# A change to a kernel

A Trainium2 kernel in raw Bass. Each change is traced through the code before it is run; then its result is given, and at the end why.

## The inputs

From the reference program:

~~~python
D_MODEL = 1024
BATCH = 1
SEQ = 256
DEPTH = 1
MEM_LEN = 256
EPS = 1e-6
LRU_WIDTH = 512
LRU_BLOCKS = 8
LRU_BLOCK = LRU_WIDTH // LRU_BLOCKS
CONV_WIDTH = 4
LRU_C = 8.0
MLA_HEADS = 8
QK_NOPE = 64
QK_ROPE = 32
QK_HEAD = QK_NOPE + QK_ROPE
V_DIM = 64
Q_LORA = 256
KV_LORA = 128
MLA_WIDTH = MLA_HEADS * V_DIM
ROPE_THETA = 10000.0
Q_BLOCK = 128
MIX_WIDTH = LRU_WIDTH + MLA_WIDTH
OFF_Y = LRU_WIDTH
OFF_CQ = 2 * LRU_WIDTH
OFF_CKV = OFF_CQ + Q_LORA
OFF_KR = OFF_CKV + KV_LORA
IN_COLS = OFF_KR + QK_ROPE
MEM_HEADS = 4
MEM_HEAD_DIM = 128
MEM_WIDTH = MEM_HEADS * MEM_HEAD_DIM
D_FF = 2816
FFN_CONV = 3
DEPTH_2 = 2
HEAD_DIM = 64
N_ATTN_HEADS = D_MODEL // HEAD_DIM
N_DIFF_HEADS = N_ATTN_HEADS // 4
DIL_GROUPS = ((128, 1), (512, 4), (2048, 16))
HEADS_PER_DIL = (N_ATTN_HEADS - N_DIFF_HEADS) // len(DIL_GROUPS)
N_DIL_HEADS = HEADS_PER_DIL * len(DIL_GROUPS)
DIL_WIDTH = N_DIL_HEADS * HEAD_DIM
DIFF_QK_DIM = HEAD_DIM // 2
DIFF_V_WIDTH = N_DIFF_HEADS * HEAD_DIM
def setup_inputs(seed=0):
    out = dict(first_inputs(seed))
    for name, value in second_inputs(seed + 1).items():
        if name != "x":
            out[name + "_2"] = value
    return out
def setup_inputs(seed=0):
    import zlib
    import numpy as np
    out = dict(_drawn_inputs(seed))
    spreads = {}
    factors = {'lru_b_a': 8.0,
     'lru_b_i': 8.0,
     'mem_attn_norm': 6.776,
     'mem_norm': 3.802,
     'mem_q_norm': 3.429,
     'mem_k_norm': 3.421,
     'ffn_conv_b': 3.707,
     'attn_norm_2': 2.848,
     'dil_q_gain_2': 8.0,
     'dil_k_gain_2': 8.0,
     'diff_q_gain_2': 8.0,
     'diff_k_gain_2': 5.434,
     'diff_lambda_q2_2': 6.539,
     'diff_lambda_k2_2': 2.824,
     'diff_out_gain_2': 24.886,
     'hgrn_norm_2': 33.785,
     'hgrn_out_gain_2': 109.476,
     'ffn_norm_2': 8.0,
     'moe_norm_2': 7.232}
    for name, (base, spread) in spreads.items():
        noise = np.random.default_rng([zlib.crc32(name.encode()), seed]).standard_normal(out[name].shape)
        drawn = base * np.exp(spread * noise) if base else spread * noise
        out[name] = __import__('jax').numpy.asarray(drawn.astype(out[name].dtype))
    for name, factor in factors.items():
        out[name] = (out[name] * factor).astype(out[name].dtype)
    return out
~~~

## The kernel

This version passes the check below. Parts that the changes do not touch are left out, as marked.

~~~python
import math
import numpy as np
import concourse.bass as bass
from concourse import mybir
F32 = mybir.dt.float32
I32 = mybir.dt.int32
U32 = mybir.dt.uint32
ALU = mybir.AluOpType
ACT = mybir.ActivationFunctionType
AX = mybir.AxisListType.X
P = 128
S = 256
WORK = 13312
TT = S // P
D = 1024
KD = D // P
EPS = 1e-6
# ... lines 18 to 24 stand in the diff
Q_LORA, KV_LORA, ROPE = 256, 128, 32
HEADS, NOPE, QK, VD = 8, 64, 96, 64
TAIL = Q_LORA + KV_LORA + ROPE
D_FF = 2816
# ... lines 29 to 33 left out
NE, FE = 8, 3584
ECH = FE // HALF
E_UNITS = 6 * ECH
# ... lines 37 to 39 left out
    at, out = 0, {}
# ... lines 41 to 44 left out
CONST, N_CONST = offsets([("ident", P), ("ones", P), ("inv_freq", ROPE // 2), ("reset", S),
# ... lines 46 to 61 left out
UNITS_AT, N_FIXED = offsets([("w_in_x", 2), ("w_in_tail", 2), ("w_in_y", 2), ("w_mem_kv", 4), ("w_uq", 1), ("w_ukv", 1), ("w_out", 4),
# ... lines 63 to 65 left out
N_UNITS = N_FIXED + NE * E_UNITS
FIRST_RAW = N_FIXED % RAW
assert E_UNITS % RAW == 0 and E_UNITS % SPLIT == 0
EXPERT_ORDER = []
for _c in range(ECH + 1):
    if _c < ECH:
        EXPERT_ORDER += [("gate", _c, 0), ("gate", _c, 1), ("up", _c, 0), ("up", _c, 1)]
    if _c > 0:
        EXPERT_ORDER += [("down", _c - 1, 0), ("down", _c - 1, 1)]
UNIT_OF = {u: j for j, u in enumerate(EXPERT_ORDER)}
NARROW_ORDER = []
for _c in range(ECH + 1):
    if _c < ECH:
        NARROW_ORDER += [("gate", _c, 0), ("up", _c, 0), ("gate", _c, 1), ("up", _c, 1)]
    if _c > 0:
        NARROW_ORDER += [("down", _c - 1, 0), ("down", _c - 1, 1)]
# ... lines 82 to 95 stand in the diff
M = 64
TURN = (0, 1, 2, 6, 3, 7, 4, 5)
OVER = 2 * NE
DIL_SLOPES = [2.0 ** (-8.0 * (h + 1) / 16) for h in range(16)]
NORMS = ["attn_norm", "mem_norm", "mem_attn_norm", "ffn_norm", "attn_norm_2", "ffn_norm_2", "hgrn_norm_2", "moe_norm_2"]
def build(nc, units_d, consts_d, cols_d, rows_d, lru_w_d, x_d, mem_d, pos_d, out_d):
    def sb(name, shape, dt=F32):
# ... lines 103 to 115 stand in the diff
    rows = sb("rows", [N_ROWS])
    pos = sb("pos", [TT], I32)
# ... lines 118 to 124 stand in the diff
    consts_r = nc.alloc_sbuf_tensor_at("consts_r", [P, N_CONST], F32R, offset=consts_at)
    ps = nc.alloc_psum_tensor("ps", [P, 8, HALF], F32)
    taken = [0]
    def tiny(n):
        taken[0] += n
        assert taken[0] <= 416
        return small[:, taken[0] - n:taken[0]]
    def area(at, *shape, of=None):
        n = int(np.prod(shape))
        assert at + n <= WORK
        v = (work if of is None else of)[:, at:at + n]
        if len(shape) == 2:
            v = v.rearrange("p (a b) -> p a b", a=shape[0])
# ... lines 138 to 143 stand in the diff
        return cols[:, COLS[name] + c:COLS[name] + c + n]
    def row(name, n):
        return rows[:, ROWS[name]:ROWS[name] + n]
# ... lines 147 to 149 left out
    SHARED = {
        "oT_hi": dict(mla=4, mem=2, attn=4, hgrn=4), "hid_hi": dict(ffn=FT, ffn2=FT), "hid": dict(ffn=FT, ffn2=FT, narrow=0),
# ... lines 152 to 154 left out
        "oT_ps": dict(mla=2, mem=2, attn=4, hgrn=4, narrow=0), "oT": dict(mla=4, mem=2, attn=4, hgrn=4),
# ... lines 156 to 158 left out
        "gu": dict(ffn=FT, ffn2=FT, narrow=0), "in_copied": dict(lru=8, mem=6), "in_read": dict(attn=12, hgrn=14),
        "first": dict(ffn=FT, ffn2=FT, narrow=0), "summed": dict(ffn=FT, ffn2=FT), "gated": dict(lru=1, hgrn=2), "product": dict(lru=2, ffn=FT, ffn2=FT),
        "in": dict(lru=8, mem=8, attn=16, hgrn=24), "gated_sigmoid": dict(ffn=FT, ffn2=FT, narrow=0), "gated_read": dict(ffn=FT, ffn2=FT),
# ... lines 162 to 168 left out
    def sem(name):
        shared = place.get(name, (name, 0))[0]
        if shared not in sems:
            sems[shared] = nc.alloc_semaphore(shared)
        return sems[shared]
    def reached(name, value):
        return sem(name), value + place.get(name, (name, 0))[1]
    def tile_of(name, i):
        return reached(name, 3 * (i // TT) + 2 + i % TT)
    raw_loaded = [sem(f"raw_loaded{i}") for i in range(RAW)] + [sem(name) for name in ("lru_w_loaded", "mem_loaded",)]
# ... lines 179 to 198 left out
    dist_at = CONST["dist"]
# ... lines 200 to 205 left out
    xn_flat = xn[:].rearrange("p t d -> p (t d)")
# ... lines 207 to 237 left out
    parts = [area(2048 * i, TT, D, of=work_r) for i in range(2)]
    before_b, ones_b = [work_b[:, 25600 + P * i:25600 + P * (i + 1)] for i in range(2)]
    sel_b = work_b[:, 25856:25856 + TT * NE].rearrange("p (t e) -> p t e", t=TT)
# ... lines 241 to 247 stand in the diff
    Gw = junk[:, 0:256].rearrange("p (t s) -> p t s", t=TT)
    slot, slot1, slot64 = const("slot", P), const("slot1", P), const("slot64", P)
    ey, yl = area(4608, HALF), area(5120, HALF)
# ... lines 251 to 313 left out
    dec = tiny(32)
    attn_ms, attn_std = junk[:, 128:208], junk[:, 208:288]
    rh, rl = sb("rh", [KD * NE], F32R), sb("rl", [KD * NE], F32R)
# ... lines 317 to 333 stand in the diff
    narrow_row_and_gate = junk[:, 478:482]
    over = sb("over", [1], I32)
    xsel = rcmp[1][:, 0:TT * NE].rearrange("p (t e) -> p t e", t=TT)
# ... lines 337 to 339 left out
    def narrow_after(g, c):
        return E_UNITS * g + (4 if c == 0 else 6 * c + 2)
    def group_of(g):
# ... lines 343 to 362 stand in the diff
    @block.tensor
    def _(pe):
        newest = [0]
        def unit(n):
            pe.wait_ge(sem("hi_made"), n + 1)
            newest[0] = n
            return wh[:, n % SPLIT, :], wl[:, n % SPLIT, :]
        def rest_made():
            pe.wait_ge(sem("lo_made"), newest[0] + 1)
# ... lines 372 to 1148 left out
        def group(g):
            wide, h, first_s, narrow_s = group_of(g)
            def wide_unit(what):
                j = UNIT_OF[what]
                pe.wait_ge(sem("hi_made"), N_FIXED + E_UNITS * h + j + 1)
                s = (N_FIXED + j) % SPLIT
                return by_k((wh[:, s, :], wl[:, s, :]), 4 if what[0] != "down" else 2, HALF if what[0] != "down" else D)
            def wide_rest(what):
                return lambda: pe.wait_ge(sem("lo_made"), N_FIXED + E_UNITS * h + UNIT_OF[what] + 1)
# ... lines 1158 to 1276 left out
        def expert(p, i):
# ... lines 1278 to 1283 left out
            def rest_of(what):
                return lambda: pe.wait_ge(sem("lo_made"), of(E_UNITS, N_FIXED + UNIT_OF[what] + 1))
            def unit_of(what):
                j = UNIT_OF[what]
                pe.wait_ge(sem("hi_made"), of(E_UNITS, N_FIXED + j + 1))
# ... lines 1289 to 1291 left out
            def down(d, half):
# ... lines 1293 to 1354 left out
        with nc.tensor.If(nc.tensor.value_load(over[0:1, 0:1], min_val=0, max_val=1)):
# ... lines 1356 to 1362 left out
    def _(sp_):
        sp_.dma_start(cols[:], cols_d).then_inc(sem("cols_loaded"), 16)
        for t in range(TT):
            sp_.dma_start(x[:, t, :], x_d[:, t, :]).then_inc(sem(f"x{t}_loaded"), 16)
        early = CONST["reset"]
# ... lines 1368 to 1374 stand in the diff
                sp_.wait_ge(sem("lo_made"), n - RAW + 1)
            load(n, n, units_d[n])
            if n == 2:
                sp_.dma_start(consts[:, early:CONST["dist"]], consts_d[:, early:CONST["dist"]]).then_inc(sem("consts_loaded"), 16)
            if n == 3:
                sp_.dma_start(lru_w[:], lru_w_d).then_inc(sem("lru_w_loaded"), 16)
            if n == RAW - 1:
# ... lines 1382 to 1392 stand in the diff
                sp_.wait_ge(*reached("narrow_gu", g * E_UNITS + NARROW_OF[what] + 1))
# ... lines 1394 to 1428 stand in the diff
        made = [0]
        def hi_to(m):
            for n in range(made[0], m):
# ... lines 1432 to 1438 stand in the diff
            src = mem if name == "mem_norm" else x
            if 0 in tiles:
                if name == "attn_norm":
                    pass
                elif name == "mem_norm":
                    act.wait_ge(*reached("mem_loaded", 16))
                elif name not in SCALED_LATER:
# ... lines 1446 to 1481 left out
        def scales(n):
            act.wait_ge(*reached("scale_ps", n))
            A(scale_row, ps[:, 4, 0:S], ACT.Copy).then_inc(sem("scale_row"), 1)
# ... lines 1485 to 1487 left out
        def attention(stage, between={}):
            heads, a = ATT_HEADS[stage], att[stage]
            n = len(heads)
            for i in range(n + 1):
                if i < n:
# ... lines 1493 to 1495 left out
                    for t in range(TT):
                        A(a["p"][i % 3][:, t * S:(t + 1) * S], ps[:, i % 2, t * S:(t + 1) * S], ACT.Exp,
                          bias=a["nmax"][:, 2 * i + t:2 * i + t + 1], scale=(a["scale"][:, t, i:i + 1] if a["scale"] is not None else 1.0),
                          accum_out=a["sum"][:, 2 * i + t:2 * i + t + 1]).then_inc(sem(stage + "_att_probs"), 1)
                j = i - 1
                if j >= 0:
# ... lines 1502 to 1506 left out
                    A(a["pT"][j % 2], ps[:, 2, :], ACT.Copy).then_inc(sem(stage + "_att_probsT"), 1)
                if i in between:
                    between[i]()
        def oT_high(stage, groups, gain=1.0):
# ... lines 1511 to 1518 left out
        def lru_in_copied(j):
            act.wait_ge(*reached("lru_in", j + 1))
            dst, b = (xrp[:, j, 3:3 + S], 4 + j) if j < LC else (yg[:, j - LC, :], j - LC + 2)
            A(dst, ps[:, b, 0:S], ACT.Copy).then_inc(sem("lru_in_copied"), 1)
        def mem_copied(j):
            act.wait_ge(*tile_of("mem_in", j))
            A((ek, ev, eq)[j // 2][:, j % 2, :], ps[:, 4 + j % 4, :], ACT.Copy).then_inc(sem("mem_in_copied"), 1)
# ... lines 1526 to 1535 left out
        for t in range(TT):
            act.wait_ge(*tile_of("tail", t))
            A(tail[:, t, :], ps[:, t, 0:TAIL], ACT.Copy).then_inc(sem("tail_copied"), 1)
# ... lines 1539 to 1561 left out
        A(z, z, ACT.Sigmoid, scale=2.0 * math.sqrt(2.0 / math.pi) * 0.044715).then_inc(sem("gelu_sig"), 1)
# ... lines 1563 to 1588 left out
        for t in range(TT):
            for h in range(2):
                act.wait_ge(*reached("mla_q", 2 * t + h + 1))
                A(mq[:, t * HEADS + 4 * h:t * HEADS + 4 * h + 4, :],
                  ps[:, 2 * t + h, 0:384].rearrange("p (a b) -> p a b", a=4), ACT.Copy).then_inc(sem("mla_q_copied"), 1)
# ... lines 1594 to 1599 left out
        for t in range(TT):
            for h in range(2):
# ... lines 1602 to 1604 left out
                A(mv[:, t, h * 256:(h + 1) * 256].rearrange("p (a b) -> p a b", a=4), kv[:, :, NOPE:NOPE + VD],
                  ACT.Copy).then_inc(sem("mla_kv_copied"), 1)
# ... lines 1607 to 1622 left out
        A(hTh[:, 0:LC, :], th[0][:], ACT.Copy).then_inc(sem("lru_hi"), 1)
# ... lines 1624 to 1645 left out
        def mem_query(u):
            act.wait_ge(*reached("mem_in", 7 + u))
            A(eq[:, :, S * u:S * (u + 1)], ps[:, 4 + u, :].rearrange("p (t c) -> p t c", t=TT),
              ACT.Copy).then_inc(sem("mem_in_copied"), 1)
# ... lines 1650 to 1653 left out
        def mem_exponentials(i):
# ... lines 1655 to 1658 left out
            for t in range(TT):
                A(a["p"][i % 3][:, t * S:(t + 1) * S], ps[:, i % 2, t * S:(t + 1) * S], ACT.Exp,
                  bias=a["nmax"][:, 2 * i + t:2 * i + t + 1], scale=mem_scale(i)[:, t:t + 1],
                  accum_out=a["sum"][:, 2 * i + t:2 * i + t + 1]).then_inc(sem("mem_att_probs"), 1)
        def mem_probsT(i):
# ... lines 1664 to 1666 left out
            A(att["mem"]["pT"][i % 2], ps[:, 2, :], ACT.Copy).then_inc(sem("mem_att_probsT"), 1)
        def mem_oT_high(g):
            act.wait_ge(*reached("mem_oT_ps", g + 1))
            A(hTh[:, 2 * g:2 * g + 2, :], ps[:, MEM_OT[g], :].rearrange("p (a b) -> p a b", a=2),
              ACT.Copy).then_inc(sem("mem_oT_hi"), 1)
# ... lines 1672 to 1694 left out
        for f in range(FT + 2):
            if f < FT:
                act.wait_ge(*reached("ffn_gu", f + 1))
                b = 2 * (f % 2)
                A(gu[f % 2], ps[:, b:b + 2, 0:S], ACT.Copy).then_inc(sem("ffn_first"), 1)
# ... lines 1700 to 1712 left out
            if f >= 2:
                j = f - 2
                act.wait_ge(*reached("ffn_product", j + 1))
                A(hidh[:, j, :], sg[j % 4], ACT.Copy).then_inc(sem("ffn_hid_hi"), 1)
        hi_to(UNITS_AT["attn_w_in"] + 2)
        norm("attn_norm_2", UNITS_AT["attn_w_in"] + 3)
        at = UNITS_AT["attn_w_in"]
# ... lines 1720 to 1746 left out
        def turned(j):
# ... lines 1748 to 1750 left out
            A(apT[j % 2][:], ps[:, PT_BANK, 0:DIST_W], ACT.Copy).then_inc(sem("dil_att_probsT"), 1)
        def attn_oT_high(n):
            act.wait_ge(*reached("attn_oT_ps", n + 1))
            A(oTh[n], ps[:, QT_BANK, :].rearrange("p (a b) -> p a b", a=2), ACT.Copy).then_inc(sem("attn_oT_hi"), 1)
# ... lines 1755 to 1842 left out
        for f in range(FT + 2):
            if f < FT:
                b = 2 * (f % 2)
                act.wait_ge(*reached("ffn2_gu", f + 1))
                A(gu2[f % 4], ps[:, b:b + 2, 0:S], ACT.Copy).then_inc(sem("ffn2_first"), 1)
# ... lines 1848 to 1851 left out
            if 1 <= f <= FT:
                j = f - 1
                act.wait_ge(*reached("ffn2_product", j + 1))
                A(hidh[:, j, :], sg[j % 4], ACT.Copy).then_inc(sem("ffn2_hid_hi"), 1)
        hi_to(UNITS_AT["hgrn_w_in"] + 2)
        A(rh[:], col("moe_w_router_2", 0, KD * NE), ACT.Copy).then_inc(sem("router_hi"), 1)
# ... lines 1858 to 1861 left out
        at = UNITS_AT["hgrn_w_in"]
# ... lines 1863 to 1871 left out
        def values(half, t):
            act.wait_ge(*reached("hgrn_in", (9, 21)[half] + t))
            A(gv[half][:, t, :], ps[:, t, :], ACT.Copy).then_inc(sem("hgrn_in_read"), 1)
# ... lines 1875 to 1897 left out
        def keys_turned(half, b):
# ... lines 1899 to 1901 left out
            A(kstT[:, 2 * b:2 * b + 2, :], ps[:, 5 - b, :].rearrange("p (a c) -> p a c", a=2),
              ACT.Copy).then_inc(sem("hgrn_keysT_copied"), 1)
# ... lines 1904 to 1914 left out
        def out_turned(half, b):
            act.wait_ge(*reached("hgrn_oT_ps", 2 * half + b + 1))
# ... lines 1917 to 1984 left out
        for h in range(2):
            cs = slice(h * HALF, (h + 1) * HALF)
            for t in range(TT):
                A(parts[0][:, t, cs], x[:, t, cs], ACT.Copy, scale=token_scale[:, t:t + 1]).then_inc(sem("tokens_part"), 1)
# ... lines 1989 to 1995 left out
        def group(g):
            wide, h, first_s, narrow_s = group_of(g)
            wide_next = g + 1 < NG and GROUPS[g + 1][0] is not None
            def hi(j, g=g):
                n = STREAM_AT[g, 0, EXPERT_ORDER[j]]
                act.wait_ge(*raw_of(n))
                act.wait_ge(sem("unit_used"), E_UNITS * group_of(g)[1] + j + 1)
                A(wh[:, (N_FIXED + j) % SPLIT, :], raw_at(n), ACT.Copy).then_inc(sem("hi_made"), 1)
            def wide_silu(c):
                act.wait_ge(sem("unit_used"), E_UNITS * h + UNIT_OF["gate", c, 1] + 1 + SPLIT)
                act.wait_ge(sem("hidden"), ECH * h + c + 2)
                A(esg, ps[:, 0, :], ACT.Silu).then_inc(sem("gate_silu"), 1)
            def hidden_high(c):
                act.wait_ge(sem("hidden_transposed"), ECH * h + c + 1)
                A(ehh[c % 2][:], ps[:, 2, :].rearrange("p (a b) -> p a b", a=4), ACT.Copy).then_inc(sem("hidden_hi"), 1)
            def narrow_read(c):
# ... lines 2012 to 2014 left out
                A(ey, ps[:, 3, :], ACT.Copy).then_inc(sem("narrow_first"), 1)
# ... lines 2016 to 2019 left out
            for c in range(ECH):
# ... lines 2021 to 2034 left out
                if c == 3:
# ... lines 2036 to 2038 left out
                    A(both_rows_and_gates[:, o], ps[:, 2, o], ACT.Copy).then_inc(sem("bank7_free"), 2)
                if wide:
                    hidden_high(c)
                if wide and c == ECH - 1:
                    act.wait_ge(sem("unit_used"), E_UNITS * (h + 1) + SPLIT)
# ... lines 2044 to 2060 left out
            act.wait_ge(*reached("narrow_gu", E_UNITS * (g + 1)))
            A(yl, ps[:, 7, :], ACT.Copy, scale=narrow_row_and_gate[:, 3:4]).then_inc(sem("y_scaled"), 2)
        def over_experts():
            with nc.scalar.Fori(0, NE) as p:
                for i in range(2):
                    expert(p, i)
        def expert(p, i):
# ... lines 2068 to 2070 left out
                return p * (2 * m) + (NE * m + i * m + n)
            def bank7(k):
                return p * 6 + (6 * NG + k)
            def hi(j):
# ... lines 2075 to 2081 stand in the diff
            for q, (what, c, half) in enumerate(EXPERT_ORDER):
                if what == "up" and half == 1:
                    act.wait_ge(sem("unit_used"), of(E_UNITS, q + 1 + SPLIT))
                    act.wait_ge(sem("hidden"), of(ECH, c + 2))
                    A(esg, ps[:, 2 * (c % 2), :], ACT.Silu).then_inc(sem("gate_silu"), 1)
                if what == "down" and c == ECH - 2 and half == 0:
                    act.wait_ge(sem("bank7_full"), bank7(5 + i))
                    act.wait_ge(sem("out_written"), every(16, 16 * TT))
                    A(slot_row_and_gate, ps[:, 7, 0:4], ACT.Copy).then_inc(sem("bank7_free"), 1)
                if q == E_UNITS - 1:
                    act.wait_ge(sem("bank7_free"), bank7(5 + i))
                    act.wait_ge(sem("unit_used"), of(E_UNITS, E_UNITS + SPLIT))
                    for h in range(2):
                        A(y[:, h * HALF:(h + 1) * HALF], ps[:, 4 + h, :], ACT.Copy,
                          scale=slot_row_and_gate[:, 3:4]).then_inc(sem("y_scaled"), 1)
                if what == "down" and c == ECH - 2 and half == 0:
                    hidden_high(ECH - 1)
                if what == "down" and c == ECH - 1 and half == 0 and i == 1:
                    for r in range(4):
                        tokens_high(r, bank7(7 + r), width=S)
                hi(q + SPLIT)
                if what == "gate" and half == 1 and c > 0:
# ... lines 2104 to 2109 left out
        with nc.scalar.If(nc.scalar.value_load(over[0:1, 0:1], min_val=0, max_val=1)):
            for r in range(4):
                tokens_high(r, NG * 6 + 1 + r, width=S)
# ... lines 2113 to 2119 stand in the diff
        G_ = nc.gpsimd
        G_.memset(junk[:], 1.0).then_inc(sem("idle_columns"), 1)
        pool.wait_ge(*reached("mla_kv", 4))
        pool.dma_start(consts[:, CONST["dist"]:], consts_d[:, CONST["dist"]:]).then_inc(sem("dist_loaded"), 16)
        pool.wait_ge(*reached("hgrn_oT_ps", 4))
        pool.wait_ge(sem("consts_loaded"), 16)
        G_.tensor_copy(before_b, const("before", P)).then_inc(sem("masks"), 1)
# ... lines 2127 to 2151 left out
        for g, (wide, narrow) in enumerate(GROUPS):
# ... lines 2153 to 2157 left out
        with nc.gpsimd.If(nc.gpsimd.value_load(over[0:1, 0:1], min_val=0, max_val=1)):
            for e in range(NE, NE + OVER):
                add_rows(e, TT + e, 6 * NG + (e - NE) // 2 * 6 + 5 + e % 2)
            pool.wait_ge(sem("out_written"), 16 * (TT + NE + OVER))
    @block.vector
    def _(dve):
        V = nc.vector
# ... lines 2165 to 2169 left out
        def settle():
            step(V.tensor_copy(lam4[:, 7:8], ones[:, 0:1]))
        made = [0]
# ... lines 2173 to 2179 stand in the diff
            for g in range(groups):
                dve.wait_ge(*reached(stage + "_oT_hi", g + 1))
                V.scalar_tensor_tensor(out=hTl[:, 2 * g:2 * g + 2, :], in0=ps[:, g, :].rearrange("p (a b) -> p a b", a=2),
                                       scalar=gain, in1=hTh[:, 2 * g:2 * g + 2, :].bitcast(F32), op0=ALU.mult,
                                       op1=ALU.subtract).then_inc(sem(stage + "_oT"), 1)
        def tile_mean(name, t):
            i = NORM_OF[name]
            dve.wait_ge(*reached("norm_ssq", 2 * i + t + 1))
            V.tensor_scalar(msum[:, 2 * i + t:2 * i + t + 1], ssq[:, 2 * i + t:2 * i + t + 1], 1.0 / D, EPS, ALU.mult,
                            ALU.add).then_inc(sem("norm_ms"), 1)
        def tile_rows(name, t):
# ... lines 2191 to 2193 left out
            V.tensor_scalar(xn[:, t, :], x[:, t, :], rstd[:, 2 * i + t:2 * i + t + 1], None, ALU.mult).then_inc(sem("norm_xn"), 1)
# ... lines 2195 to 2301 left out
        step(V.scalar_tensor_tensor(out=sp["p"], in0=sp["p"], scalar=1.0, in1=sp["s"], op0=ALU.add, op1=ALU.mult))
        step(V.tensor_scalar(sp["c"], sp["c"], 0.0, -8.0, ALU.max, ALU.mult))
        V.scalar_tensor_tensor(out=sp["out"], in0=sp["p"], scalar=-16.0, in1=sp["c"], op0=ALU.mult,
                               op1=ALU.add).then_inc(sem("softplus"), 1)
# ... lines 2306 to 2365 left out
        V.scalar_tensor_tensor(out=z, in0=z, scalar=1.0 / 0.044715, in1=yg[:], op0=ALU.add,
                               op1=ALU.mult).then_inc(sem("gelu_z"), 1)
# ... lines 2368 to 2578 left out
        at = UNITS_AT["attn_w_in"]
# ... lines 2580 to 2600 left out
        def biased(i):
            _, _, _, dist, slope, n = score_of(i)
# ... lines 2603 to 2789 left out
        at = UNITS_AT["hgrn_w_in"]
# ... lines 2791 to 2982 left out
        V.scalar_tensor_tensor(out=tmp, in0=before_in, scalar=1.0, in1=sel, op0=ALU.add, op1=ALU.mult)
        step(V.scalar_tensor_tensor(out=load_of, in0=total, scalar=1.0, in1=const("others", NE), op0=ALU.add, op1=ALU.mult))
# ... lines 2985 to 3002 left out
        step(V.tensor_tensor(sums, by_turn, const("unit0", NE).unsqueeze(1).to_broadcast(one_each), ALU.mult))
        step(V.tensor_reduce(in_turn_of, sums, AX, ALU.add))
        V.tensor_copy(order[:], in_turn_of).then_inc(sem("ordered"), 1)
# ... lines 3006 to 3071 left out
        def weigh(e, by, weights=Gw, rows_by=row_and_gate):
            for t in range(TT):
                V.tensor_scalar(weights[:, t, :], by, places[:, bass.ds(e, 1), t], None, ALU.is_equal)
            V.tensor_copy(rows_by[:, :, 3], gates[:, bass.ds(e, 1), :]).then_inc(sem("weighted"), 1)
        def group(g):
            wide, h, first_s, narrow_s = group_of(g)
            wide_next = g + 1 < NG and GROUPS[g + 1][0] is not None
            def lo(j, g=g):
                s = (N_FIXED + j) % SPLIT
                dve.wait_ge(sem("hi_made"), N_FIXED + E_UNITS * group_of(g)[1] + j + 1)
                V.tensor_tensor(wl[:, s, :], raw_at(STREAM_AT[g, 0, EXPERT_ORDER[j]]), wh[:, s, :].bitcast(F32),
                                ALU.subtract).then_inc(sem("lo_made"), 1)
            def wide_hidden(c):
                dve.wait_ge(sem("gate_silu"), ECH * h + c + 1)
                dve.wait_ge(sem("unit_used"), E_UNITS * h + UNIT_OF["up", c, 1] + 1 + SPLIT)
                V.tensor_tensor(eh[c % 2], esg, ps[:, 1, :], ALU.mult).then_inc(sem("hidden"), 1)
# ... lines 3088 to 3133 left out
            for j in range(SPLIT - 1) if wide_next else ():
                lo(j, g + 1)
            narrow_hidden(ECH - 1)
            if wide_next:
                lo(SPLIT - 1, g + 1)
            for q in (2, 3):
                next_tokens(q)
        def over_experts():
            with nc.vector.Fori(0, NE) as p:
                for i in range(2):
                    expert(p, i)
        def expert(p, i):
            def of(m, n):
                return p * (2 * m) + (NH * m + i * m + n)
            def bank7(k):
                return p * 6 + (6 * NG + k)
# ... lines 3150 to 3156 stand in the diff
                V.tensor_tensor(ehl[c % 2][:], ps[:, 6, :].rearrange("p (a b) -> p a b", a=4),
                                ehh[c % 2][:].bitcast(F32), ALU.subtract).then_inc(sem("expert_hid"), 1)
            lo(SPLIT - 1)
            for q, (what, c, half) in enumerate(EXPERT_ORDER):
                if what == "up" and half == 1:
# ... lines 3162 to 3164 left out
                    V.tensor_tensor(eh[c % 2], esg, ps[:, 2 * (c % 2) + 1, :], ALU.mult).then_inc(sem("hidden"), 1)
                if what == "down" and c == ECH - 2 and half == 0:
                    hidden_low(ECH - 1)
                if (what, c, half) in (("up", ECH - 1, 1), ("down", ECH - 2, 0)):
                    lo(q - 1 + SPLIT)
                if q < E_UNITS - 2 and (what, c) != ("up", ECH - 1):
                    lo(q + SPLIT)
                if what == "gate" and half == 1 and c > 0:
                    hidden_low(c - 1)
                if q == 12:
                    dve.wait_ge(sem("bank7_full"), bank7(4 + i))
                    weigh(p * 2 + (NE + i), slot)
# ... lines 3177 to 3181 left out
            lo(E_UNITS - 2 + SPLIT)
        for g in range(NG):
            group(g)
        with nc.vector.If(nc.vector.value_load(over[0:1, 0:1], min_val=0, max_val=1)):
            dve.wait_ge(sem("bank7_full"), NG * 6)
            over_tables()
            choose(NE)
            for r in range(4):
                tokens_low(r, NH * 4 + 1 + r, wide=True)
# ... lines 3191 to 3197 stand in the diff
def constants():
    c = np.zeros((P, N_CONST), np.float32)
    def put(name, v):
        v = np.asarray(v, np.float32).reshape(P, -1)
        c[:, CONST[name]:CONST[name] + v.shape[1]] = v
    p = np.arange(P)
    put("ident", np.eye(P))
    put("ones", np.ones((P, P)))
    put("inv_freq", np.broadcast_to(10000.0 ** (-np.arange(0, ROPE, 2) / ROPE), (P, ROPE // 2)))
    put("reset", np.broadcast_to(np.arange(S) % CHUNK != 0, (P, S)))
    put("chunk_causal", (p[:, None] % CHUNK) <= (p[None, :] % CHUNK))
    put("slot", np.broadcast_to(p, (P, P)))
    put("before", p[:, None] < p[None, :])
    put("slot1", np.broadcast_to(p + 1, (P, P)))
# ... lines 3212 to 3218 stand in the diff
    put("out_row", np.concatenate([row, 2 * row, 2 * row + 1], axis=2))
    put("tie", np.broadcast_to((np.arange(NE)[None, :] < np.arange(NE)[:, None]).reshape(1, -1), (P, NE * NE)))
    dist = []
    for window, dilation in ((128, 1), (512, 4), (2048, 16), (S, 1)):
        for t in range(TT):
            gap = (t * P + p)[:, None] - np.arange(P * (t + 1))[None, :]
            dist.append(np.where((gap >= 0) & (gap % dilation == 0) & (gap <= window), gap, FAR))
    put("dist", np.concatenate(dist, axis=1))
    return c
def by_feature(v, n):
    return np.moveaxis(np.asarray(v, np.float32).reshape(-1, n, P), 2, 0).reshape(P, -1)
def k_tiles(w):
    k, n = w.shape
    return w.reshape(k // P, P, n).transpose(1, 0, 2).reshape(P, -1)
def lay_out(a):
    f = {k: np.asarray(v) for k, v in a.items()}
    cols = np.zeros((P, N_COLS), np.float32)
    for name in COLS:
        v = f[name]
        n = {"ffn_conv_w": 2 * FT, "ffn_conv_b": 2 * FT}.get(name, max(1, v.shape[-1] // P))
        if name in ("dil_q_gain_2", "dil_k_gain_2", "diff_q_gain_2", "diff_k_gain_2"):
            m = np.tile(v.reshape(-1), P // v.size)[:, None]
        elif name in ("mla_q_norm", "mla_k_norm"):
            m = np.pad(v.reshape(-1), (0, P - v.size))[:, None]
        elif name == "moe_w_router_2":
            m = k_tiles(v[0])
        else:
            m = by_feature(v, n)
        cols[:, COLS[name]:COLS[name] + m.shape[1]] = m
    rows = np.zeros((1, N_ROWS), np.float32)
    for name in ROWS:
        rows[0, ROWS[name]:ROWS[name] + f[name].size] = f[name].reshape(-1)
# ... lines 3251 to 3256 stand in the diff
    def by_halves(at, w, width=HALF):
        for j in range(w.shape[1] // width):
            for half in range(2):
                put(at + 2 * j + half, k_tiles(w[half * HALF:(half + 1) * HALF, j * width:(j + 1) * width]))
    def by_rows(at, w):
        for j in range(w.shape[0] // S):
            put(at + j, k_tiles(w[j * S:(j + 1) * S]))
# ... lines 3264 to 3268 left out
    put(U["w_uq"], k_tiles(f["w_uq"][0]))
    put(U["w_ukv"], k_tiles(f["w_ukv"][0]))
# ... lines 3271 to 3275 left out
    for name, gate, up in (("w_up", w_up[:, :D_FF], w_up[:, D_FF:]),
                           ("ffn_gate_up", f["ffn_w_gate_2"][0], f["ffn_w_up_2"][0])):
# ... lines 3278 to 3282 left out
    for j in range(4):
# ... lines 3284 to 3287 left out
        put(U["attn_w_in"] + 3 * j + 2, np.concatenate([w_attn[k, :, v0:v0 + 256] for k in range(KD)], axis=1))
    by_rows(U["attn_w_out"], np.roll(f["attn_w_out_2"][0], S, axis=0))
    by_rows(U["ffn_w_down"], f["ffn_w_down_2"][0])
    w_hg = f["hgrn_w_in_2"][0]
    for half in range(2):
        cut = slice(half * HALF, (half + 1) * HALF)
        wq, wf, wv, wg = [w_hg[:, D * i:D * (i + 1)][:, cut] for i in range(4)]
# ... lines 3295 to 3300 left out
    for e in range(NE):
        for j, (what, c, half) in enumerate(EXPERT_ORDER):
            w = f[f"moe_w_{what}_2"][0, e]
            if what == "down":
# ... lines 3305 to 3311 stand in the diff
        for d in range(2):
            for c in range(LC):
                for b in range(2):
                    gates[64 * b:64 * b + 64, d, i, c, 64 * b:64 * b + 64] = w[d, 2 * c + b]
    def token_major(v):
        return np.ascontiguousarray(v.reshape(TT, P, -1).transpose(1, 0, 2))
    return {"units": units, "consts": constants(), "cols": cols, "rows": rows,
            "lru_w": gates.reshape(P, 16, P), "x": token_major(f["x"]),
            "mem": token_major(f["mem"]),
            "pos": np.ascontiguousarray(f["positions"].reshape(TT, P).T.astype(np.int32))}
def kernel(**inputs):
# ... lines 3323 to 3326 left out
    args = [nc.dram_tensor("in_" + name, a.shape, mybir.dt.from_np(a.dtype), kind="ExternalInput").ap()
# ... lines 3328 to 3333 left out
~~~

## The check

Each version is built for the chip and then run in the instruction-level simulator with its race detector on. The run must end, and the outputs must be finite and agree with the reference within bounds. A version can fail by a data race, a semaphore race, a deadlock, NaN or inf, wrong values, a read of memory that it has not written, or a refusal by the build. The simulator fills memory that was never written with NaN and refuses most reads of bytes that still belong to an earlier tile.

## Change 1, to the kernel above

~~~diff
--- before.py
+++ after.py
@@ -18,7 +18,7 @@
 HALF = 512
 UNIT = 2048
 RAW = 7
-RING = RAW + 2
+RING = RAW + 3
 SPLIT = 3
 LRU_W = 512
 LC = LRU_W // P
@@ -82,14 +82,21 @@
 NARROW_OF = {u: j for j, u in enumerate(NARROW_ORDER)}
 GROUPS = ((0, 1), (None, 2), (3, 4), (5, 6), (None, 7))
 NG, NH = len(GROUPS), sum(_w is not None for _w, _ in GROUPS)
-STREAM = [(0, 0, _u) for _u in EXPERT_ORDER[:SPLIT]]
+NARROW_IN_PAIRS = []
+for _c in range(ECH + 1):
+    if _c < ECH:
+        NARROW_IN_PAIRS += [("gate", _c, 0), ("gate", _c, 1), ("up", _c, 0), ("up", _c, 1)]
+    if _c > 0:
+        NARROW_IN_PAIRS += [("down", _c - 1, 0), ("down", _c - 1, 1)]
+AHEAD = 4
+STREAM = [(0, 0, _u) for _u in EXPERT_ORDER[:AHEAD]]
 for _g, (_w, _) in enumerate(GROUPS):
     for _c in range(ECH):
-        _at = 6 * _c + (1 if _c == 0 else -2) + (2 if _c == 0 else 3)
+        _at = AHEAD if _c == 0 else 2 + 6 * _c
         _wide = EXPERT_ORDER[_at:_at + (4 if _c == 0 else 6)] if _w is not None else []
-        STREAM += [(_g, 0, _u) for _u in _wide] + [(_g, 1, _u) for _u in NARROW_ORDER if _u[1] == _c - (_u[0] == "down")]
+        STREAM += [(_g, 0, _u) for _u in _wide] + [(_g, 1, _u) for _u in NARROW_IN_PAIRS if _u[1] == _c - (_u[0] == "down")]
     if _g + 1 < NG and GROUPS[_g + 1][0] is not None:
-        STREAM += [(_g + 1, 0, _u) for _u in EXPERT_ORDER[:SPLIT]]
+        STREAM += [(_g + 1, 0, _u) for _u in EXPERT_ORDER[:AHEAD]]
     STREAM += [(_g, 1, ("down", ECH - 1, _h)) for _h in range(2)]
 STREAM_AT = {_u: N_FIXED + _n for _n, _u in enumerate(STREAM)}
 assert len(STREAM) == len(STREAM_AT) == NE * E_UNITS
@@ -103,13 +110,13 @@
         return nc.alloc_sbuf_tensor(name, [P] + shape, dt)
     wh = sb("wh", [SPLIT, UNIT], F32R)
     wl = sb("wl", [SPLIT, UNIT], F32R)
-    x = sb("x", [TT, D])
     hT_at = nc.sbuf_base
     hT_both = sb("hT_both", [2, KD, S], F32R)
     hTh, hTl = hT_both[:, 0, :, :], hT_both[:, 1, :, :]
-    xn = sb("xn", [TT, D])
     work_at = nc.sbuf_base
-    work = sb("work", [WORK])
+    work_and_x = sb("work_and_x", [WORK + UNIT])
+    work = work_and_x[:, 0:WORK]
+    x = work_and_x[:, WORK:].rearrange("p (t d) -> p t d", t=TT)
     consts_at = nc.sbuf_base
     consts = sb("consts", [N_CONST])
     cols = sb("cols", [N_COLS])
@@ -118,7 +125,8 @@
     junk = sb("junk", [HALF])
     small = sb("small", [416])
     sb("pad", [(-nc.sbuf_base % 128) // 4])
-    raw = sb("raw", [RAW, UNIT])
+    raw = sb("raw", [RAW + 1, UNIT])
+    xn = raw[:, RAW, :].rearrange("p (t d) -> p t d", t=TT)
     hTh_f, hTl_f = [nc.alloc_sbuf_tensor_at(f"hT_f{i}", [P, KD, S], F32, offset=hT_at + 4 * KD * S * i) for i in range(2)]
     work_r = nc.alloc_sbuf_tensor_at("work_r", [P, WORK], F32R, offset=work_at)
     work_b = nc.alloc_sbuf_tensor_at("work_b", [P, 2 * WORK], mybir.dt.bfloat16, offset=work_at)
@@ -138,6 +146,9 @@
         if len(shape) == 3:
             v = v.rearrange("p (a b c) -> p a b c", a=shape[0], b=shape[1])
         return v
+    def routing_area(at, *shape):
+        v = consts[:, CONST["dist"] + at:CONST["dist"] + at + int(np.prod(shape))]
+        return v if len(shape) == 1 else v.rearrange("p (a b) -> p a b", a=shape[0])
     def const(name, n, at=0):
         return consts[:, CONST[name] + at:CONST[name] + at + n]
     def col(name, c, n=1):
@@ -241,7 +252,7 @@
     ehh = [area(8192 + 512 * b, 4, P, of=work_r) for b in range(2)]
     ehl = [area(9216 + 512 * b, 4, P, of=work_r) for b in range(2)]
     eh = [area(10240 + 512 * b, HALF) for b in range(2)]
-    esg = area(11264, HALF)
+    esg = consts[:, dist_at:dist_at + HALF]
     y = area(6144, D)
     TOKEN_BANKS, LATER_BANKS = (7, 2, 3, 1), (0, 1, 6, 2)
     G = area(4096, TT, 2 * P, of=work_r)
@@ -317,17 +328,17 @@
     alpha = sb("alpha", [2, 24])
     rt = junk[:, 328:408].rearrange("p (i t e) -> p i t e", i=5, t=TT)
     logitsT = work[0:NE, 12992:12992 + S]
-    rcmp = [area(12288 + 128 * i, TT * NE * NE) for i in range(2)]
-    slots = area(11776, NE + OVER + 2, TT)
-    places = area(11828, NE + OVER, TT)
-    gates = area(11876, NE + OVER, TT)
-    by_turn = area(11924, NE, NE)
-    place_of, gate_of = area(11988, TT, NE), area(12004, TT, NE)
-    load_of, turn_of, in_turn_of = area(12020, NE), area(12028, NE), area(12036, NE)
+    rcmp = [routing_area(HALF + 128 * i, TT * NE * NE) for i in range(2)]
+    slots = routing_area(768, NE + OVER + 2, TT)
+    places = routing_area(820, NE + OVER, TT)
+    gates = routing_area(868, NE + OVER, TT)
+    by_turn = routing_area(916, NE, NE)
+    place_of, gate_of = routing_area(980, TT, NE), routing_area(996, TT, NE)
+    load_of, turn_of, in_turn_of = routing_area(1012, NE), routing_area(1020, NE), routing_area(1028, NE)
     order = sb("order", [NE], I32)
     counted_slots = junk[:, 442:466].rearrange("p (i e) -> p i e", i=TT + 1)
     row_and_gate = junk[:, 466:474].rearrange("p (t c) -> p t c", t=TT)
-    narrow_weights, narrow_rows = area(7680, TT, P), area(12044, TT, 4)
+    narrow_weights, narrow_rows = area(7680, TT, P), routing_area(1036, TT, 4)
     both_rows_and_gates = junk[:, 474:482]
     slot_row_and_gate = junk[:, 474:478]
     out_row = sb("out_row", [3], U32)
@@ -343,20 +354,30 @@
         wide, narrow = GROUPS[g]
         before = sum(w is not None for w, _ in GROUPS[:g])
         return wide is not None, before, narrow - (wide is not None), narrow
+    def raw_slot(n):
+        return raw[:, (n - N_FIXED) % RAW, :]
     def slot_of(n):
         m = (n - N_FIXED) % RING
         return n % RAW if n < N_FIXED else (N_FIXED + m) % RAW if m < RAW else m
     def fixed_loads(slot):
         return len(range(slot, N_FIXED, RAW)) if slot < RAW else 1
+    FIRST_PAIR = N_FIXED + RAW + 1
+    def signal_of(n):
+        return slot_of(n if n < FIRST_PAIR else n - (n - N_FIXED) % 2)
     def raw_of(n):
-        return raw_loaded[slot_of(n)], 16 * (fixed_loads(slot_of(n)) + (n - N_FIXED) // RING + 1)
+        return raw_loaded[signal_of(n)], 16 * (fixed_loads(signal_of(n)) + (n - N_FIXED) // RING + 1)
     def raw_again(j):
         slot = (N_FIXED + j) % RAW
-        before = sum(slot_of(n) == slot for n in range(N_FIXED, N_UNITS))
+        before = len([n for n in range(N_FIXED, N_UNITS)
+                      if signal_of(n) == slot and (n < FIRST_PAIR or (n - N_FIXED) % 2 == 0)])
         return raw_loaded[slot], 16 * (fixed_loads(slot) + before + j // RAW + 1)
-    spare = [xn_flat, x[:].rearrange("p t d -> p (t d)")]
     def raw_at(n):
-        return raw[:, slot_of(n), :] if slot_of(n) < RAW else spare[slot_of(n) - RAW]
+        m = (n - N_FIXED) % RING
+        at = WORK - UNIT + UNIT * (m - RAW - 1)
+        return raw[:, m, :] if m <= RAW else work_and_x[:, at:at + UNIT]
+    def raw_pair(n):
+        m = (n - N_FIXED) % RING
+        return raw[:, m:m + 2, :].rearrange("p a n -> p (a n)") if m < RAW else work_and_x[:, WORK - UNIT:]
     def counted(ins, name, by=1):
         counts[name] = counts.get(name, 0) + by
         ins.then_inc(sem(name), by)
@@ -1368,7 +1389,7 @@
         sp_.dma_start(consts[:, 0:early], consts_d[:, 0:early]).then_inc(sem("params"), 16)
         sp_.dma_start(pos[:], pos_d).then_inc(sem("params"), 16)
         def load(n, slot_n, source):
-            sp_.dma_start(raw[:, slot_n % RAW, :], source).then_inc(raw_loaded[slot_n % RAW], 16)
+            sp_.dma_start(raw_slot(slot_n), source).then_inc(raw_loaded[slot_n % RAW], 16)
         head = RAW + FIRST_RAW
         for n in range(head):
             if n >= RAW:
@@ -1382,11 +1403,17 @@
                 sp_.wait_ge(*reached("norm_transposed", 4))
                 sp_.dma_start(mem[:], mem_d).then_inc(sem("mem_loaded"), 16)
                 sp_.dma_start(rows[:], rows_d.partition_broadcast(P)).then_inc(sem("rows_loaded"), 16)
-        assert (N_FIXED + RAW - head) % RAW == 0 and all(u[:2] == (0, 0) for u in STREAM[:RAW])
-        with nc.sync.Fori(0, (N_FIXED + RAW - head) // RAW) as g:
+        pairs_d = units_d.rearrange("(a b) p n -> a (b p n)", b=2).rearrange("a (p m) -> a p m", p=P)
+        def of_pair(pair, half):
+            return pairs_d[pair][:, half * UNIT:(half + 1) * UNIT]
+        assert (N_FIXED - head) % RAW == 0 and STREAM[:RAW + 1] == [(0, 0, u) for u in EXPERT_ORDER[:RAW + 1]]
+        with nc.sync.Fori(0, (N_FIXED - head) // RAW) as g:
             for j in range(RAW):
                 sp_.wait_ge(sem("lo_made"), g * RAW + (head + j - RAW + 1))
                 load(None, head + j, units_d[g * RAW + (head + j)])
+        for n in range(N_FIXED, N_FIXED + RAW):
+            sp_.wait_ge(sem("lo_made"), n - RAW + 1)
+            load(None, n, of_pair(n // 2, n % 2))
         def freed(n):
             g, narrow, what = STREAM[n - N_FIXED]
             if narrow:
@@ -1394,35 +1421,44 @@
             else:
                 sp_.wait_ge(sem("lo_made"), N_FIXED + group_of(g)[1] * E_UNITS + UNIT_OF[what] + 1)
         sp_.wait_ge(sem("ordered"), 1)
-        at = [nc.sync.value_load(order[0:1, s:s + 1], min_val=N_FIXED, max_val=N_FIXED + (NE - 1) * E_UNITS) for s in range(NE)]
-        for n in range(N_FIXED + RAW, N_UNITS):
+        at = [nc.sync.value_load(order[0:1, s:s + 1], min_val=N_FIXED // 2, max_val=(N_FIXED + (NE - 1) * E_UNITS) // 2) for s in range(NE)]
+        sp_.wait_ge(*reached("hgrn_oT_ps", 4))
+        n = N_FIXED + RAW
+        sp_.dma_start(raw_at(n), of_pair(at[0] + RAW // 2, RAW % 2)).then_inc(raw_loaded[signal_of(n)], 16)
+        for n in range(FIRST_PAIR, N_UNITS, 2):
             g, narrow, what = STREAM[n - N_FIXED]
+            assert what[2] == 0 and STREAM[n + 1 - N_FIXED] == (g, narrow, (what[0], what[1], 1))
             if n - RING >= N_FIXED:
-                freed(n - RING)
-            elif n == N_FIXED + RAW:
-                sp_.wait_ge(*reached("hgrn_oT_ps", 4))
+                for overwritten in (n - RING, n - RING + 1):
+                    freed(overwritten)
             else:
                 sp_.wait_ge(sem("out_written"), 16 * TT)
                 sp_.wait_ge(sem("tokens_left"), 2)
-            sp_.dma_start(raw_at(n), units_d[at[GROUPS[g][narrow]] + UNIT_OF[what]]).then_inc(raw_loaded[slot_of(n)], 16)
+            sp_.dma_start(raw_pair(n), pairs_d[at[GROUPS[g][narrow]] + UNIT_OF[what] // 2]).then_inc(raw_loaded[signal_of(n)], 16)
         def again(n, before, source):
             sp_.wait_ge(sem("lo_made"), before)
-            load(None, n, units_d[source])
+            load(None, n, source)
         sp_.wait_ge(sem("routed"), 1)
         with nc.sync.If(nc.sync.value_load(over[0:1, 0:1], min_val=0, max_val=1)):
             sp_.wait_ge(*reached("narrow_gu", NG * E_UNITS))
             made_before = N_FIXED + NH * E_UNITS
-            groups = NE * E_UNITS // RAW
-            for j in range(RAW):
-                load(None, N_UNITS + j, units_d[N_FIXED + j])
+            twice = 2 * RAW
+            groups = NE * E_UNITS // twice
+            for j in range(twice):
+                if j < RAW:
+                    load(None, N_UNITS + j, of_pair((N_FIXED + j) // 2, j % 2))
+                else:
+                    again(N_UNITS + j, made_before + j - RAW + 1, of_pair((N_FIXED + j) // 2, j % 2))
             with nc.sync.Fori(1, groups) as g:
-                for j in range(RAW):
-                    again(N_UNITS + j, g * RAW + (made_before + j - RAW + 1), g * RAW + (N_FIXED + j))
+                for j in range(twice):
+                    again(N_UNITS + j, g * twice + (made_before + j - RAW + 1),
+                          of_pair(g * RAW + (N_FIXED + j) // 2, j % 2))
             with nc.sync.Fori(0, groups) as g:
-                for j in range(RAW):
-                    again(N_UNITS + j, g * RAW + (made_before + NE * E_UNITS + j - RAW + 1), g * RAW + (N_FIXED + j))
+                for j in range(twice):
+                    again(N_UNITS + j, g * twice + (made_before + NE * E_UNITS + j - RAW + 1),
+                          of_pair(g * RAW + (N_FIXED + j) // 2, j % 2))
             for j in range(SPLIT):
-                again(N_UNITS + j, made_before + OVER * E_UNITS + j - RAW + 1, N_FIXED + j)
+                again(N_UNITS + j, made_before + OVER * E_UNITS + j - RAW + 1, of_pair((N_FIXED + j) // 2, j % 2))
     @block.scalar
     def _(act):
         A = nc.scalar.activation
@@ -1432,7 +1468,7 @@
                 act.wait_ge(raw_loaded[n % RAW], 16 * (n // RAW + 1))
                 if n >= SPLIT:
                     act.wait_ge(*released[n - SPLIT])
-                A(wh[:, n % SPLIT, :], raw[:, n % RAW, :], ACT.Copy).then_inc(sem("hi_made"), 1)
+                A(wh[:, n % SPLIT, :], raw_slot(n), ACT.Copy).then_inc(sem("hi_made"), 1)
             made[0] = max(made[0], m)
         def norm_stats(name, tiles=range(TT), last=True):
             i = NORM_OF[name]
@@ -2075,7 +2111,7 @@
                 n = N_FIXED + j
                 act.wait_ge(raw_again(j)[0], p * (32 * E_UNITS // RAW) + raw_again(i * E_UNITS + j)[1])
                 act.wait_ge(sem("unit_used"), of(E_UNITS, j + 1))
-                A(wh[:, n % SPLIT, :], raw[:, n % RAW, :], ACT.Copy).then_inc(sem("hi_made"), 1)
+                A(wh[:, n % SPLIT, :], raw_slot(n), ACT.Copy).then_inc(sem("hi_made"), 1)
             def hidden_high(c):
                 act.wait_ge(sem("hidden_transposed"), of(ECH, c + 1))
                 A(ehh[c % 2][:], ps[:, 6, :].rearrange("p (a b) -> p a b", a=4), ACT.Copy).then_inc(sem("hidden_hi"), 1)
@@ -2113,7 +2149,7 @@
             for n in range(N_UNITS, N_UNITS + SPLIT):
                 act.wait_ge(*raw_again(n - N_UNITS))
                 act.wait_ge(sem("unit_used"), NH * E_UNITS + n - N_UNITS + 1)
-                A(wh[:, n % SPLIT, :], raw[:, n % RAW, :], ACT.Copy).then_inc(sem("hi_made"), 1)
+                A(wh[:, n % SPLIT, :], raw_slot(n), ACT.Copy).then_inc(sem("hi_made"), 1)
             over_experts()
     @block.gpsimd
     def _(pool):
@@ -2173,7 +2209,7 @@
         def lo_to(m):
             for n in range(made[0], m):
                 dve.wait_ge(sem("hi_made"), n + 1)
-                V.tensor_tensor(wl[:, n % SPLIT, :], raw[:, n % RAW, :], wh[:, n % SPLIT, :].bitcast(F32),
+                V.tensor_tensor(wl[:, n % SPLIT, :], raw_slot(n), wh[:, n % SPLIT, :].bitcast(F32),
                                 ALU.subtract).then_inc(sem("lo_made"), 1)
             made[0] = max(made[0], m)
         def oT_low(stage, groups, gain=1.0):
@@ -3150,7 +3186,7 @@
             def lo(j):
                 n = N_FIXED + j
                 dve.wait_ge(sem("hi_made"), of(E_UNITS, n + 1))
-                V.tensor_tensor(wl[:, n % SPLIT, :], raw[:, n % RAW, :], wh[:, n % SPLIT, :].bitcast(F32),
+                V.tensor_tensor(wl[:, n % SPLIT, :], raw_slot(n), wh[:, n % SPLIT, :].bitcast(F32),
                                 ALU.subtract).then_inc(sem("lo_made"), 1)
             def hidden_low(c):
                 dve.wait_ge(sem("hidden_hi"), of(ECH, c + 1))
@@ -3191,7 +3227,7 @@
             for j in range(SPLIT - 1):
                 n = N_UNITS + j
                 dve.wait_ge(sem("hi_made"), N_FIXED + NH * E_UNITS + j + 1)
-                V.tensor_tensor(wl[:, n % SPLIT, :], raw[:, n % RAW, :], wh[:, n % SPLIT, :].bitcast(F32),
+                V.tensor_tensor(wl[:, n % SPLIT, :], raw_slot(n), wh[:, n % SPLIT, :].bitcast(F32),
                                 ALU.subtract).then_inc(sem("lo_made"), 1)
             over_experts()
     block_cm.__exit__(None, None, None)
@@ -3212,7 +3248,7 @@
     put("slot64", np.broadcast_to(p % M, (P, P)))
     put("others", np.broadcast_to(np.arange(NE) > 0, (P, NE)))
     put("turn", np.broadcast_to(TURN, (P, NE)))
-    put("unit0", np.broadcast_to(N_FIXED + E_UNITS * np.arange(NE), (P, NE)))
+    put("unit0", np.broadcast_to((N_FIXED + E_UNITS * np.arange(NE)) // 2, (P, NE)))
     put("cap", np.broadcast_to([P if e in [w for w, _ in GROUPS] else M for e in range(NE)], (P, NE)))
     put("token", p[:, None] + P * np.arange(TT)[None, :])
     row = (TT * p[:, None] + np.arange(TT)[None, :])[:, :, None]
@@ -3251,6 +3287,8 @@
     units = np.zeros((N_UNITS, P, UNIT), np.float32)
     def put(n, m):
         units[n, :, 0:m.shape[1]] = m
+    def put_pair(n, m):
+        units[n:n + 2].reshape(P, 2, UNIT)[:, :, :] = np.stack(m, axis=1)
     def by_columns(at, w):
         for j in range(w.shape[1] // S):
             put(at + j, k_tiles(w[:, j * S:(j + 1) * S]))
@@ -3305,7 +3343,9 @@
                 w = w[c * HALF + half * S:c * HALF + (half + 1) * S]
             else:
                 w = w[half * HALF:(half + 1) * HALF, c * HALF:(c + 1) * HALF]
-            put(N_FIXED + e * E_UNITS + j, k_tiles(w))
+            beside = [k_tiles(w)] if half == 0 else beside + [k_tiles(w)]
+            if half == 1:
+                put_pair(N_FIXED + e * E_UNITS + j - 1, beside)
     gates = np.zeros((P, 2, 2, LC, P), np.float32)
     for i, name in enumerate(("lru_w_a", "lru_w_i")):
         w = f[name][0]
~~~

### Trace

1. Hunks in order.
 - Constants: `RING` 9 to 10. `NARROW_IN_PAIRS` and `AHEAD` = 4 rebuild `STREAM`.
 - SBUF: `x` becomes the tail of `work_and_x`, `xn` becomes `raw[:, RAW, :]`, and `raw` has 8 slots.
 - `routing_area` places data in the `dist` columns of `consts`. `esg`, `rcmp`, `slots`, `places`, `gates`, `by_turn` and `narrow_rows` move there.
 - Slot helpers: `raw_slot`, `signal_of`, `raw_of`, `raw_again`, `raw_at`, `raw_pair`.
 - Sync queue: fixed loads, stream loads by pairs, overflow loads; `order` counts pairs.
 - ACT and DVE read `raw_slot(n)`.
 - Host: `unit0` is halved; `put_pair` lays two units side by side.

2. Space. `xn` (8192 B) leaves and `raw` gains 8192 B; `x` moves into `work_and_x` at equal size. The net is zero. Both are multiples of 128, so `pad` keeps its length. `work_at` is taken immediately before `work_and_x`, so the aliases `work_r` and `work_b` still match `work`.

3. Stream contents. `ECH` = 7, `E_UNITS` = 42. For a wide expert: 4 ahead, then [4:8] at c=0, [8:14] at c=1, up to [32:38] at c=5, and [38:44], cut to 4 units, at c=6. That is 4+4+30+4 = 42. Narrow: 4 at c=0, 6 for each of c=1..6, 2 final downs = 42. `STREAM[:8]` is `EXPERT_ORDER[:8]`, so the new assert holds. Every block has even length and each pair is (half 0, half 1), so the pair assert holds from offset 8 to the last pair at offset 334.

4. Parity. Is N_FIXED even, as `of_pair(n // 2, n % 2)` and `unit0 // 2` need? Part of `UNITS_AT` is left out. The visible entries give 2+2+2+4+1+1+4 = 16. The weight shapes suggest 4 for memory, 33 for each FFN, 16 for attention and 20 for HGRN: 122, even. This is an estimate rather than a printed total.

5. Host layout against DMA. `units[n:n + 2].reshape(P, 2, UNIT)` is a contiguous view, so the assignment writes through. `pairs_d` reads the same 2·128·2048 block as [128, 4096]. Gate/up `k_tiles` is 4·512 = 2048 wide and down is 2·1024 = 2048, so `np.stack` fits. `raw_pair` gives [P, 4096]. Largest pair index with 122: (122+294)/2 + 20 = 228, and the table has (122+336)/2 = 229. In bounds.

6. Slots. Offsets 0 to 6 go to raw[0..6], and `raw_slot` gives the same. Offset 7 gives raw[7], the bytes of `xn`; its source `of_pair(at[0] + 3, 1)` is unit 7. Offset 8 gives m=8: work[11264:13312]; m=9 is `x`. The pair at m=6 fills raw[6] and raw[7], which agrees with `raw_at`. In the fixed phase, writer and both readers use (n-N_FIXED)%7.

7. Semaphore index. `raw_loaded` has 9 entries, yet `slot_of` can return 9. Does anything index 9? `signal_of` rounds down to an even offset from FIRST_PAIR on, so m is in {0,2,4,6,8}; below it m ≤ 7. Index 9 is never reached.

8. Semaphore values. Offset 7 uses `lru_w_loaded`: 16·(1+0+1) = 32, after its own 16. Offset 8 uses `mem_loaded`: 32; offset 18 expects 48, the third increment. Offset 10 reuses offset 0's semaphore and expects one load more. Offset 11 rounds to 10 with the same value. From offset 10 on, a later load on one semaphore is issued only after `freed` of the unit that waited for the former, so no two are in flight together. `raw_again` counts single loads plus pair heads, as the queue issues them.

9. Deadlock on the ring. A pair at n waits for n-10 and n-9.
 - Offset 10 (narrow ups) needs wide 0 and 1 in `lo_made`, which precede narrow work.
 - Offset 12 (wide 8, 9) needs wide 2, 3; `hi(3)` needs unit 0 used, with units 0 to 3 loaded.
 - Offset 16 (wide 12, 13) needs wide 6, 7, hence unit 4 used; all are loaded.
 - Offset 22 (narrow down of c=0) needs wide 8, 9, hence unit 6 used. PE uses it before the narrow down of c=0. The former stream also needed wide 9 before the second half of this down.
 - Middle: the next period repeats twelve later; offset 34 needs wide 14, 15.
 - Boundary: next-group units 0 to 3 need wide 38 to 41, whose needs are all earlier. The final narrow downs need only `gate` of c=6. The next narrow gates need next-group 0, 1, and the ups 2, 3; `hi(3)` needs only unit 0 used.
 
 NARROW_ORDER takes gate0, up0, gate1, up1, while pairs bring both gates first; no load waits for a unit consumed after it. The group body's exact `hi` order is partly left out.

10. Routing space. `dist` is 4·(128+256) = 1536 columns. `esg` 0–512, `rcmp` 512–768, `slots` 768+52 = 820, `places` 868, `gates` 916, `by_turn` 980, `place_of` 996, `gate_of` 1012, three of 8 to 1036, `narrow_rows` 1044. No overlap and inside `dist`. Is `dist` still needed? Its printed use is the attention bias on DVE, which precedes routing. `dist_at` already existed, and the lines after it are left out.

11. Work top. Could the DMA at offset 8 hit live data? Former residents from 11264 include the moved buffers, the bf16 masks at 12800–12936, and `logitsT` at 12992–13248. Counting and logits precede `ordered`, and the load also waits `out_written` 16·TT and `tokens_left` 2, the same waits that protected `x`. `eh` ends exactly at 11264. Whether `over_tables` rereads the masks is not printed.

12. The `xn` slot keeps its wait: `ordered`, then `hgrn_oT_ps` 4 before offset 7. `xn[:]` on a view is the same form as `ehh[c % 2][:]`.

13. Overflow. 336/14 = 24 groups; each trip advances 7 pairs, `g * RAW`. The first trip's j=7 waits made_before+1, the later trips g·14+made_before+j-6. N_UNITS-N_FIXED = 336 is a multiple of 7, so semaphore and slot agree.

14. Weighing. No printed line yields a fault. The riskiest new access is the pair DMA into work[11264:] and `x`, closed by `sp_.wait_ge(sem("tokens_left"), 2)` with the `out_written` wait and the moved routing buffers. Residual risk lies in unseen residents of those bytes or of `dist`, and in N_FIXED's parity. The forecast is a pass.

Verdict before the run: it passes the check (chance of passing: 76 in 100).

### Result

The version passed the check. It also gave the right result on a Trainium2 chip.

## Why change 1 passed

A near version read memory that it had not written, or went out of bounds:

~~~text
RuntimeError: Attempt to read data for sbuf tensor raw_and_xn_49 (id: 20) accessed memory that's potentially conflicting with
  - raw (line 110, 
~~~

From that version to this one:

~~~diff
--- before.py
+++ after.py
@@ -115,6 +115,7 @@
     hTh, hTl = hT_both[:, 0, :, :], hT_both[:, 1, :, :]
     work_at = nc.sbuf_base
-    work = sb("work", [WORK])
-    x = sb("x", [TT, D])
+    work_and_x = sb("work_and_x", [WORK + UNIT])
+    work = work_and_x[:, 0:WORK]
+    x = work_and_x[:, WORK:].rearrange("p (t d) -> p t d", t=TT)
     consts_at = nc.sbuf_base
     consts = sb("consts", [N_CONST])
@@ -125,9 +126,6 @@
     small = sb("small", [416])
     sb("pad", [(-nc.sbuf_base % 128) // 4])
-    raw_base = nc.sbuf_base
-    raw = sb("raw", [RAW, UNIT])
-    xn = sb("xn", [TT, D])
-    raw_and_xn = nc.alloc_sbuf_tensor_at("raw_and_xn", [P, RAW + 1, UNIT], F32, offset=raw_base)
-    work_and_x = nc.alloc_sbuf_tensor_at("work_and_x", [P, 2, UNIT], F32, offset=work_at + 4 * (WORK - UNIT))
+    raw = sb("raw", [RAW + 1, UNIT])
+    xn = raw[:, RAW, :].rearrange("p (t d) -> p t d", t=TT)
     hTh_f, hTl_f = [nc.alloc_sbuf_tensor_at(f"hT_f{i}", [P, KD, S], F32, offset=hT_at + 4 * KD * S * i) for i in range(2)]
     work_r = nc.alloc_sbuf_tensor_at("work_r", [P, WORK], F32R, offset=work_at)
@@ -376,8 +374,9 @@
     def raw_at(n):
         m = (n - N_FIXED) % RING
-        return raw_and_xn[:, m, :] if m <= RAW else work_and_x[:, m - RAW - 1, :]
+        at = WORK - UNIT + UNIT * (m - RAW - 1)
+        return raw[:, m, :] if m <= RAW else work_and_x[:, at:at + UNIT]
     def raw_pair(n):
         m = (n - N_FIXED) % RING
-        return (raw_and_xn[:, m:m + 2, :] if m < RAW else work_and_x[:]).rearrange("p a n -> p (a n)")
+        return raw[:, m:m + 2, :].rearrange("p a n -> p (a n)") if m < RAW else work_and_x[:, WORK - UNIT:]
     def counted(ins, name, by=1):
         counts[name] = counts.get(name, 0) + by
~~~

The easiest place to break is a raw slot's name. `load` writes units at offsets 0 to 6 through `raw_slot`, a slice of `raw`. The MoE `hi` and `lo` in `group` read them through `raw_at`, and `xn` owns the eighth slot. One pair must also span `raw[6]` and that slot.

The near version overlaid a second tensor, `raw_and_xn`, on `raw` and `xn`, and `raw_at` read through it. Its message is a read of `raw_and_xn` conflicting with `raw`. The likely first case is `hi` in group 0: bytes loaded as `raw`, read as `raw_and_xn`. The rule comes from the message and the check's text: most reads through one tensor of bytes last written through another are refused, even at the same address.

Here `raw = sb("raw", [RAW + 1, UNIT])` is one tensor, `xn` is its view, and `raw_slot`, `raw_at` and `raw_pair` all slice it. `work_and_x` likewise holds `work` and `x` as views, so the pair at m=8 crosses both without an overlay. The retained `work_r` and `work_b` overlays do not serve `raw_at` or `raw_pair`.

The handover of `xn` keeps the `hgrn_oT_ps` wait, and that of `x` keeps `out_written` and `tokens_left`.

The trace in hindsight. Steps 6 to 9 carried the forecast, with slots, semaphore values and ring order checked. Step 6 compared addresses ("`raw_slot` gives the same") and never asked under which tensor the bytes were written, which is what sank the near version; its reasons were therefore only part of the case.

Step 9 is false in its boundary claims: "next-group units 0 to 3 need wide 38 to 41" holds from group 2 to 3. Group 1 has no wide expert; there ten back gives narrow `up` of c=5 for units 0, 1 and narrow `down` of c=4 for 2, 3. "The final narrow downs need only `gate` of c=6" holds only in groups 1 and 2, where next-group units stand before those downs. In groups 0 and 3 ten back gives wide 38, 39, and the narrow gates and ups that follow need wide 40, 41 and narrow `gate` of c=6; in group 4 the final downs need narrow `up` of c=5.

Steps 4, 10 and 11 leaned on left-out lines. The pass settles that N_FIXED is even and that no unseen resident broke this run; the total 122 stays an estimate.

To carry over. When buffers are merged so that one transfer can span them, check that the transferred data is written and read through views of one allocated tensor, not a second tensor laid over the same bytes, and then check the waits that hand over the old contents.
